# A change to a kernel

A Trainium2 kernel in raw Bass. Each change is traced through the code before it is run; then its result is given, and at the end why.

## The inputs

From the reference program:

~~~python
D_MODEL = 1024
BATCH = 1
SEQ = 256
DEPTH = 2
A_HEADS = 8
A_HEAD_DIM = 64
A_WIDTH = A_HEADS * A_HEAD_DIM
MOBA_BLOCK = 256
MOBA_TOPK = 3
MOBA_Q_CHUNK = 64
REL_BUCKETS = 32
REL_MAX_DIST = 128
S5_WIDTH = D_MODEL - A_WIDTH
S5_GROUP = 16
S5_GROUPS = S5_WIDTH // S5_GROUP
S5_STATE = 64
C_HEADS = 8
C_HEAD_DIM = D_MODEL // C_HEADS
C_WIDTH = C_HEADS * C_HEAD_DIM
C_CONV = 4
C_CHUNK = 64
D_FF = 4 * D_MODEL
N_EVEN = (DEPTH + 1) // 2
N_ODD = DEPTH // 2
DN_ALPHA = (2 * DEPTH) ** 0.25
DN_BETA = (8 * DEPTH) ** -0.25
LN_EPS = 1e-5
RMS_EPS = 1e-6
L2_EPS = 1e-6
NEG_INF = -1e30
kernel_name = 'moba_s5_gated_deltanet_deepnorm_hybrid'
~~~

The reference program's inputs, by name, type and shape:

~~~text
x: float32 [1, 256, 1024]
rel_table: float32 [32, 8]
ev_w_in: float32 [1, 1024, 2048]
ev_w_out: float32 [1, 1024, 1024]
s5_lambda_re: float32 [1, 32, 64]
s5_lambda_im: float32 [1, 32, 64]
s5_b_re: float32 [1, 32, 64, 16]
s5_b_im: float32 [1, 32, 64, 16]
s5_c_re: float32 [1, 32, 16, 64]
s5_c_im: float32 [1, 32, 16, 64]
s5_d: float32 [1, 512]
s5_log_dt: float32 [1, 32]
s5_w_glu: float32 [1, 512, 512]
s5_b_glu: float32 [1, 512]
od_w_in: float32 [1, 1024, 4112]
od_conv_w: float32 [1, 4, 3072]
od_a_log: float32 [1, 8]
od_dt_bias: float32 [1, 8]
od_norm_w: float32 [1, 128]
od_w_out: float32 [1, 1024, 1024]
ln_mix_g: float32 [2, 1024]
ln_mix_b: float32 [2, 1024]
mlp_w1: float32 [2, 1024, 4096]
mlp_w2: float32 [2, 4096, 1024]
ln_ffn_g: float32 [2, 1024]
ln_ffn_b: float32 [2, 1024]
~~~

## The kernel

This version passes the check below. Parts that the changes do not touch are left out, as marked.

~~~python
import math
from contextlib import ExitStack
import concourse.bass as bass
from concourse import mybir
P = 128
SEQ = 256
DM = 1024
TM = SEQ // P
KC = DM // P
NW = 512
AH, AD = 8, 64
AW = AH * AD
SG, SH, SN = 32, 16, 64
SW = SG * SH
NJ = SG // 2
CH, CD, CONV, CK = 8, 128, 4, 64
# ... lines 17 to 19 left out
LN_EPS, RMS_EPS, L2_EPS = 1e-5, 1e-6, 1e-6
# ... lines 21 to 28 left out
RAW, SPL = 8, 4
EV_IN, EV_OUT, GLU = 0, 16, 20
MLP_A = 26
OD_IN = MLP_A + 8 * FB
OD_OUT = OD_IN + 32
# ... lines 34 to 37 left out
LEVELS = 5
HP = P // 2
C_CH = C_LVL + LEVELS * HP
# ... lines 41 to 45 left out
def build(nc, x, rel_table, ev_w_in, ev_w_out, lam_re, lam_im, b_re, b_im, c_re, c_im, s5_d,
# ... lines 47 to 49 left out
    ALU, ACT, AX = mybir.AluOpType, mybir.ActivationFunctionType, mybir.AxisListType
    MUL, ADD, SUB, MAX = ALU.mult, ALU.add, ALU.subtract, ALU.max
    ctx = ExitStack()
    with ctx:
        def sb(name, shape, dt=f32):
            return ctx.enter_context(nc.sbuf_tensor(name, shape, dt))
        def sem(name):
            return ctx.enter_context(nc.semaphore(name))
# ... lines 58 to 71 left out
        arena = sb("arena", [P, 22000])
        ps = ctx.enter_context(nc.psum_tensor("ps", [P, 8, NW], f32))
        ident = cst[:, C_ID:C_ID + P]
        class Carve:
            def __init__(self):
                self.at = 0
            def __call__(self, *shape, rows=P):
                n = int(math.prod(shape))
                v = arena[0:rows, self.at:self.at + n]
# ... lines 81 to 86 left out
        A = Carve()
# ... lines 88 to 90 left out
        tab33 = A(AH, rows=BUCKETS + 1)
# ... lines 92 to 94 left out
        prow = A(P, rows=104)
# ... lines 96 to 100 left out
        ldt = A(2, rows=NJ)
# ... lines 102 to 118 left out
        A = Carve()
        convT = A(24, SEQ)
        kTd, qTd, vTd = convT[:, 0:8, :], convT[:, 8:16, :], convT[:, 16:24, :]
        gate = A(TM, DM)
        dv, kw, kdec = A(TM, CH, CD), A(TM, CH, CD), A(TM, CH, CD)
        NT, intraT = A(TM, CH, P), A(TM, CH, P)
        TT = A(TM, CH, P)
        T = vTd.rearrange("p a (b c) -> p (a b) c", b=2).rearrange("p (m h) c -> p m h c", m=TM)
        XX = lnp[:, 0, :].rearrange("p (a b c) -> p a b c", a=4, b=4)
        dec = A(2, 4, P)
        SM = A(24, TM, CH)
        sm = [SM[:, i] for i in range(24)]
        (BETA, XG, AXX, E1, W1, LW, DD, EQ, GR, EG, NEGEG, EKD, GC, IK, RK, DINV, SSK, SSQ, RQ, BRK2,
# ... lines 132 to 140 stand in the diff
        wba = sb("wba", [P, KC, 16])
        nw = sb("nw", [P, CD])
        wbh = sb("wbh", [P, KC, 16], f32r)
        wbl = sb("wbl", [P, KC, 16], f32r)
        alog = sb("alog", [P, CH])
        dtb = sb("dtb", [P, CH])
        egl = sb("egl", [P, 4, CH])
        scratch = nc.dram_tensor("bias_rows", [AH, GW], f32, kind="Internal").ap()
        loaded = [sem(f"slab_loaded{i}") for i in range(RAW)]
        hi_ready = sem("hi_ready")
        lo_ready = sem("lo_ready")
        slab_used = sem("slab_used")
        s_x = [sem(f"x_loaded{m}") for m in range(TM)]
        acc_ready = sem("acc_ready")
        s_cst, s_small, s_lnp = sem("consts_loaded"), sem("small_loaded"), sem("lnp_loaded")
        s_bias_in, s_bias_out = sem("bias_rows_stored"), sem("bias_loaded")
        s_out = sem("out_stored")
        s_l1 = sem("layer1_small_loaded")
        s_zero, s_c, c_padded, s_ident = sem("pads_cleared"), sem("c_loaded"), sem("c_padded"), sem("ident_loaded")
        dve_ch, act_ch, pool_ch = sem("dve_chain"), sem("act_chain"), sem("pool_chain")
        xt_ps, xt_hi, xt_lo = sem("xt_in_psum"), sem("xt_hi"), sem("xt_lo")
        ln_var, ln_rstd, ln_done = sem("ln_var"), sem("ln_rstd"), sem("ln_done")
        h_row, ht_ps, ht_hi, ht_lo = sem("h_rows"), sem("ht_in_psum"), sem("ht_hi"), sem("ht_lo")
        g_row, t_ps, t_sb = sem("proj_rows"), sem("projT_in_psum"), sem("projT")
        s_tab, s_prow, s_b, s_wba, wb_split = (
            sem("s_tab"), sem("s_prow"), sem("s_b"), sem("s_wba"), sem("wb_split"))
        tab_ready, phases_ready, rot_ready, rot_done, scan_done = (
            sem("tab_ready"), sem("phases_ready"), sem("rot_ready"), sem("rot_done"), sem("scan_done"))
        unrot_sin, unrot_cos, states_ready, h_relu = (
            sem("unrot_sin"), sem("unrot_cos"), sem("states_ready"), sem("h_relu"))
        t_init, tt_ps, tt_sb, t_first, conv_first = (
            sem("tt_init"), sem("tt_ps"), sem("tt_sb"), sem("t_first"), sem("conv_first"))
        gate_w, s5_dt, s5_ang, s5_mag = (
            sem("gate_w"), sem("s5_dt"), sem("s5_ang"), sem("s5_mag"))
        s5_par, par_ps, prow_ps, bias_ps, bias_row_sb = (
            sem("s5_par"), sem("par_ps"), sem("prow_ps"), sem("bias_ps"), sem("bias_row_sb"))
        params_sb, ph_done, b_padded, b_ps, bT_sb = (
            sem("params_sb"), sem("ph_done"), sem("b_padded"), sem("b_ps"), sem("bT_sb"))
        c_ps, cT_sb, x_ps, y_done, y_sum = (
            sem("c_ps"), sem("cT_sb"), sem("x_ps"), sem("y_done"), sem("y_sum"))
        gelu_hi, gelu_lo, z_ps, z_sig, ssm_rows = (
            sem("gelu_hi"), sem("gelu_lo"), sem("z_ps"), sem("z_sig"), sem("ssm_rows"))
        ssm_hi, ssm_lo, att_sc, att_max, att_exp = (
            sem("ssm_hi"), sem("ssm_lo"), sem("att_sc"), sem("att_max"), sem("att_exp"))
        att_pt_ps, att_pt_sb, att_o, att_rows, conv_done = (
            sem("att_pt_ps"), sem("att_pt_sb"), sem("att_o"), sem("att_rows"), sem("conv_done"))
        sq_done, ss_ps, v_silu, t1_ps, g1_row = (
            sem("sq_done"), sem("ss_ps"), sem("v_silu"), sem("t1_ps"), sem("g1_row"))
        ba_ps, ba_sb, gate_exp, cum_ps, cum_exp = (
            sem("ba_ps"), sem("ba_sb"), sem("gate_exp"), sem("cum_ps"), sem("cum_exp"))
        g_ready, dec_in, dec_ready, norm_in, norm_out = (
            sem("g_ready"), sem("dec_in"), sem("dec_ready"), sem("norm_in"), sem("norm_out"))
        kk_ps, nt_ready, rows_ps, rows_sb, nt_ps = (
            sem("kk_ps"), sem("nt_ready"), sem("rows_ps"), sem("rows_sb"), sem("nt_ps"))
        xx_ready, tx_ps, t_done, wt_ps, wt_sb = (
# ... lines 196 to 204 stand in the diff
        def psq(b, n=1):
            return ps[:, b:b + n, :].rearrange("p a b -> p (a b)")
        def in_slab(w, col, k):
            return w[256 * k:256 * k + 256, col:col + NW].rearrange("(a p) n -> p a n", p=P)
        EV_COLS = [3 * AW, 0, AW, 2 * AW]
        OD_COLS = [DM, DM + NW, 0, NW, 2 * DM, 2 * DM + NW, 3 * DM, 3 * DM + NW]
        def hi(act, s, i=0):
# ... lines 212 to 214 left out
            act.activation(whi[:, s % SPL], raw[:, s % RAW], ACT.Copy).then_inc(hi_ready, 1)
        def lo(dve, s, i=0):
            dve.wait_ge(hi_ready, s + 1 + 8 * i)
            dve.tensor_tensor(wlo[:, s % SPL], raw[:, s % RAW], whi[:, s % SPL].bitcast(f32),
                              SUB).then_inc(lo_ready, 1)
        def row_product(pe, s, m, bank, left, k0, first, last):
            lh, ll = left
            q, rows, o = s % SPL, slice(m * P, m * P + P), ps[:, bank, :]
            for kk in range(2):
                a, b = first and kk == 0, last and kk == 1
                pe.matmul(o, lh[:, k0 + kk, rows], whi[:, q, kk, :], start=a, stop=False)
                pe.matmul(o, lh[:, k0 + kk, rows], wlo[:, q, kk, :], start=False, stop=False)
                ins = pe.matmul(o, ll[:, k0 + kk, rows], whi[:, q, kk, :], start=False, stop=b)
# ... lines 228 to 242 left out
        def xt_transposes(pe, m, banks, src):
            for q, bank in enumerate(banks):
                for j in range(4):
                    c = 4 * q + j
                    ins = pe.transpose(ps[:, bank, j * P:j * P + P], src[:, m, c * P:c * P + P], ident)
                ins.then_inc(xt_ps, 1)
        XT_X, XT_ATT, XT_LN0, XT_LN1, XT_GDN, XT_LN2 = 0, 4, 6, 10, 14, 18
        def xt_upper(act, at, m, banks):
            for q, bank in enumerate(banks):
                act.wait_ge(xt_ps, at + q + 1)
                act.activation(xh[:, 4 * q:4 * q + 4, m * P:m * P + P],
                               ps[:, bank, :].rearrange("p (a b) -> p a b", a=4), ACT.Copy).then_inc(xt_hi, 1)
        def xt_lower(dve, at, m, banks):
            for q, bank in enumerate(banks):
                dve.wait_ge(xt_hi, at + q + 1)
                dve.tensor_tensor(xl[:, 4 * q:4 * q + 4, m * P:m * P + P],
                                  ps[:, bank, :].rearrange("p (a b) -> p a b", a=4),
                                  xh[:, 4 * q:4 * q + 4, m * P:m * P + P].bitcast(f32), SUB).then_inc(xt_lo, 1)
        SUM_END = (GLU + 6, MLP_A + 8 * FB, OD_OUT + 8, MLP_B + 8 * FB)
        LAST_HALF = (2, 2, 4, 2)
        def ln_stats(dve, r, m, chain):
            for j in range(2):
# ... lines 265 to 269 left out
                chain(dve.scalar_tensor_tensor(half, half, ALPHA, ps[:, 2 * m + j, :], MUL, ADD))
# ... lines 271 to 273 left out
            chain(dve.tensor_scalar(lnr[:, m:m + 1], lnm[:, m, 1:2], LN_EPS, None, ADD))
            dve.reciprocal(lnr[:, m:m + 1], lnr[:, m:m + 1]).then_inc(ln_var, 1)
        def ln_sqrt(act, r, m):
            act.wait_ge(ln_var, 2 * r + m + 1)
            act.activation(lnr[:, m:m + 1], lnr[:, m:m + 1], ACT.Sqrt).then_inc(ln_rstd, 1)
        def ln_apply(dve, r, m, chain):
# ... lines 280 to 284 left out
            dve.scalar_tensor_tensor(xrow[:, m, :], xrow[:, m, :], lnr[:, m:m + 1], lnp[:, 1, :],
                                     MUL, ADD).then_inc(ln_done, 1)
        def norm_act(act, r, at, s0):
# ... lines 288 to 290 left out
            xt_upper(act, at, 0, (4, 5))
            ln_sqrt(act, r, 1)
            xt_upper(act, at + 2, 1, (6, 7))
        def norm_dve(dve, r, at, chain):
# ... lines 295 to 297 left out
            xt_lower(dve, at, 0, (4, 5))
            ln_apply(dve, r, 1, chain)
            xt_lower(dve, at + 2, 1, (6, 7))
        def norm_pe(pe, r, at, m):
            pe.wait_ge(ln_done, TM * r + m + 1)
            xt_transposes(pe, m, (4 + 2 * m, 5 + 2 * m), xrow)
            pe.wait_ge(xt_lo, at + 2 * m + 2)
        @block.sync
        def _(sp):
# ... lines 307 to 342 left out
            for n in range(2):
                for k in range(4):
                    load(OD_OUT + 4 * n + k, in_slab(od_w_out[0], n * NW, k))
# ... lines 346 to 352 left out
            def chain(ins):
                n[0] += 1
                ins.then_inc(s, 1)
                eng.wait_ge(s, n[0])
# ... lines 357 to 364 left out
        def _(pool):
# ... lines 366 to 369 left out
            pool.sem_inc(s_zero, 1)
# ... lines 371 to 377 left out
            def tables(q):
                j, t = 2 * q, q % 2
                fine = [v[:, j:j + 2, 0:16].unsqueeze(2).to_broadcast([P, 2, 16, 16]) for v in (cost, sint)]
                rough = [v[:, j:j + 2, 16:32].unsqueeze(3).to_broadcast([P, 2, 16, 16]) for v in (cost, sint)]
# ... lines 382 to 392 left out
                pool.tensor_tensor(ts_, ts_, tt, ADD).then_inc(tab_ready, 1)
# ... lines 394 to 409 left out
            for s in range(MLP_A, MLP_A + 4):
                lo(pool, s)
            with pool.Fori(0, FB) as j:
                squares(0, j)
            for s in range(OD_IN, OD_IN + 4):
                lo(pool, s)
            for b in range(4):
                pool.wait_ge(nt_ready, b + 1)
                pair = cst[:, C_PAIR:C_PAIR + P].unsqueeze(1).to_broadcast([P, 4, P])
                chain(pool.tensor_tensor(tile4(TT, b), tile4(NT, b), pair, MUL))
                pool.tensor_tensor(tile4(TT, b), tile4(TT, b), ident.unsqueeze(1).to_broadcast([P, 4, P]),
                                   ADD).then_inc(t_init, 1)
            pool.wait_ge(g1_row, TM * 8)
            for m in range(TM):
# ... lines 424 to 429 stand in the diff
                squares(1, j)
        @block.scalar
        def _(act):
            chain = chained(act, act_ch)
            act.dma_start(ldt, log_dt[0].rearrange("(j g) -> j g", g=2)).then_inc(s_small, 16)
# ... lines 435 to 449 left out
            act.dma_start(alog[:, :], a_log.to_broadcast([P, CH])).then_inc(s_l1, 16)
            act.dma_start(dtb[:, :], dt_bias.to_broadcast([P, CH])).then_inc(s_l1, 16)
            act.dma_start(nw[:, :], norm_w.to_broadcast([P, CD])).then_inc(s_l1, 16)
# ... lines 453 to 459 left out
            for m in range(TM):
                xt_upper(act, XT_X + 2 * m, m, (4 + 2 * m, 5 + 2 * m))
# ... lines 462 to 475 left out
            def rows_out(g, dst):
                for m in range(TM):
                    act.wait_ge(slab_used, EV_IN + 4 * g + 4)
                    act.activation(dst[:, m, :], ps[:, 4 + m, :], ACT.Copy).then_inc(g_row, 1)
            def transposed_out(g, dst, scale):
                act.wait_ge(t_ps, g + 1)
                act.activation(dst.rearrange("p a b -> p (a b)"), psq(2, 2), ACT.Copy,
# ... lines 483 to 491 left out
            act.activation(wbh[:, :, :], wba[:, :, :], ACT.Copy).then_inc(wb_split, 1)
# ... lines 493 to 504 left out
            for h in range(AH):
# ... lines 506 to 517 left out
                act.activation(att_pt, ps[:, 5, 0:GW], ACT.Copy).then_inc(att_pt_sb, 1)
            for m in range(TM):
                xt_upper(act, XT_ATT + m, m, (4 + m,))
            for c in range(4):
                act.wait_ge(y_sum, c + 1)
                chain(act.activation(yT[:, c, :], yT[:, c, :], ACT.Gelu_apprx_tanh))
                act.activation(fh[:, c, :], yT[:, c, :], ACT.Copy).then_inc(gelu_hi, 1)
# ... lines 525 to 530 left out
            for c in range(4):
                act.wait_ge(ssm_rows, c + 1)
                act.activation(xh[:, 4 + c, :], yT[:, c, :], ACT.Copy).then_inc(ssm_hi, 1)
            for s in range(GLU + 4, GLU + 6):
                hi(act, s)
            def lnp_load(g, b):
                for k, w in enumerate((g, b)):
                    act.dma_start(lnp[:, k, :], w.unsqueeze(0).to_broadcast([P, DM])).then_inc(s_lnp, 16)
# ... lines 539 to 547 left out
            def ht_upper(layer, i=0, j0=0):
                for q in range(2):
                    act.wait_ge(ht_ps, 2 * (FB * layer + j0) + q + 1 + 2 * i)
                    act.activation(fh[:, 2 * q:2 * q + 2, :],
                                   ps[:, 6 + q, :].rearrange("p (a b) -> p a b", a=2),
                                   ACT.Copy).then_inc(ht_hi, 1)
# ... lines 554 to 569 left out
            def conv_last_tap(g):
                act.wait_ge(t1_ps, g + 1)
                c0 = OD_COLS[g] // P
                for c in range(4):
                    i = 24 * (CONV - 1) + c0 + c
                    ins = act.activation(convT[:, 4 * g + c, :], ps[:, 2 + c // 2, (c % 2) * SEQ:(c % 2) * SEQ + SEQ],
                                         ACT.Copy, scale=params[:, i:i + 1])
                ins.then_inc(conv_first, 1)
            def conv_silu(g):
# ... lines 579 to 581 left out
                if g < 4:
# ... lines 583 to 585 left out
                    act.activation(sqT, v, ACT.Square).then_inc(sq_done, 1)
                else:
                    ins.then_inc(v_silu, 1)
            def od_rows_out(g):
# ... lines 590 to 592 left out
                for m in range(TM):
                    act.wait_ge(slab_used, OD_IN + 4 * g + 4)
                    if g < 6:
                        act.activation(stage[:, g % 2, m, :], ps[:, b + m, :], ACT.Copy).then_inc(g1_row, 1)
                    else:
                        act.activation(gate[:, m, (g - 6) * NW:(g - 5) * NW], ps[:, b + m, :],
                                       ACT.Silu).then_inc(g1_row, 1)
            for g in range(7):
                hi(act, OD_IN + 4 * (g + 1))
                if g == 1:
                    act.wait_ge(ba_sb, 3)
                    act.activation(sm[LW], sm[W1], ACT.Ln).then_inc(gate_exp, 1)
                hi(act, OD_IN + 4 * (g + 1) + 1)
                if 1 <= g <= 6:
# ... lines 607 to 612 stand in the diff
                    act.activation(sm[BETA], ba_b, ACT.Exp, scale=-1.0).then_inc(gate_exp, 1)
                    act.activation(alog[:, :], alog[:, :], ACT.Exp).then_inc(gate_exp, 1)
                    act.wait_ge(ba_sb, 2)
                    act.activation(sm[E1], sm[AXX], ACT.Exp, scale=-1.0).then_inc(gate_exp, 1)
                if g == 1:
                    act.wait_ge(ba_sb, 4)
                    act.activation(sm[EG], sm[GC], ACT.Exp).then_inc(cum_exp, 1)
                    act.activation(egl[:, :, :].rearrange("p a b -> p (a b)"), ps[:, 1, 64:96],
                                   ACT.Exp).then_inc(cum_exp, 1)
# ... lines 622 to 631 stand in the diff
            od_rows_out(7)
            def out_of_bank(b, dst, s):
                act.activation(tile4(dst, b), ps[:, 4 + b, :].rearrange("p (a b) -> p a b", a=4),
                               ACT.Copy).then_inc(s, 1)
            for b in range(4):
                act.wait_ge(tt_ps, b + 1)
                out_of_bank(b, T, t_first)
            for n in range(4, 4 * LEVELS + 4):
                act.wait_ge(tt_ps, n + 1)
                out_of_bank(n % 4, TT, tt_sb)
            for b in range(4):
                act.wait_ge(wt_ps, b + 1)
                out_of_bank(b, WT, wt_sb)
            for s in range(OD_OUT, OD_OUT + 4):
# ... lines 646 to 660 stand in the diff
            for s in range(OD_OUT + 4, OD_OUT + 8):
                hi(act, s)
            norm_act(act, 2, XT_LN2, MLP_B)
            act.wait_ge(ln_done, TM * 3)
            lnp_load(ln_ffn_g[1], ln_ffn_b[1])
# ... lines 666 to 669 left out
        def _(dve):
            chain = chained(dve, dve_ch)
            dve.wait_ge(s5_dt, 1)
            dtb3 = ldt.unsqueeze(2).to_broadcast([NJ, 2, SN])
# ... lines 674 to 678 left out
            chain(dve.tensor_scalar(nn, th, 1 / TWO_PI, ROUND, MUL, ADD))
            chain(dve.tensor_scalar(nn, nn, ROUND, None, SUB))
            chain(dve.scalar_tensor_tensor(rr, nn, -PI_A, th, MUL, ADD))
            chain(dve.scalar_tensor_tensor(rr, nn, -PI_B, rr, MUL, ADD))
            chain(dve.scalar_tensor_tensor(rr, nn, -PI_C, rr, MUL, ADD))
# ... lines 684 to 687 left out
            chain(dve.tensor_tensor(den, den, th, ADD))
            chain(dve.reciprocal(den, den))
# ... lines 690 to 692 left out
            chain(dve.tensor_scalar(ar1, s2, -2.0, 1.0, MUL, ADD))
# ... lines 694 to 698 left out
            chain(dve.tensor_tensor(th, th, s1, ADD))
# ... lines 700 to 705 left out
            chain(dve.tensor_scalar(par16[:, 3, :], rr, ROUND16, ROUND16, ADD, SUB))
# ... lines 707 to 713 left out
            def perp(k):
                return par[:, k, :].unsqueeze(2).to_broadcast([P, NJ, 32])
            tv = cst[:, C_T:C_T + 32].unsqueeze(1).to_broadcast([P, NJ, 32])
            chain(dve.tensor_tensor(ph, perp(3), tv, MUL))
            for step in range(2):
                chain(dve.tensor_scalar(pr, ph, ROUND, ROUND, ADD, SUB))
                chain(dve.tensor_tensor(ph, ph, pr, SUB))
                if step == 0:
                    chain(dve.tensor_tensor(pr, perp(4), tv, MUL))
                    chain(dve.tensor_tensor(ph, ph, pr, ADD))
            dve.sem_inc(ph_done, 1)
            for m in range(TM):
                xt_lower(dve, XT_X + 2 * m, m, (4 + 2 * m, 5 + 2 * m))
            for s in range(0, 4):
                lo(dve, s)
            dve.wait_ge(s_b, 32)
            dve.wait_ge(s_zero, 1)
            def coef(k):
                return par[:, k, :].unsqueeze(2).to_broadcast([P, NJ, SH])
            for r, (b1, b2, op) in enumerate(((bre, bim, SUB), (bim, bre, ADD))):
                dve.tensor_tensor(btmp, coef(1), b1, MUL)
                chain(dve.tensor_tensor(btm2, coef(2), b2, MUL))
                for g in range(2):
                    rows = slice(SN * g, SN * g + SN)
                    ins = dve.tensor_tensor(bpad[rows, r, :, SH * g:SH * g + SH], btmp[rows], btm2[rows], op)
                chain(ins)
            dve.sem_inc(b_padded, 1)
            for s in range(4, 8):
                lo(dve, s)
            dve.wait_ge(b_ps, 1)
            dve.tensor_copy(bT.rearrange("p a b c -> p (a b c)"), psq(2, 2)).then_inc(bT_sb, 1)
            dve.wait_ge(c_ps, 1)
            dve.tensor_copy(cT[:, 0].rearrange("p b c -> p (b c)"), psq(0))
            dve.tensor_scalar(cT[:, 1].rearrange("p b c -> p (b c)"), psq(1), -1.0, None, MUL).then_inc(cT_sb, 1)
# ... lines 748 to 774 left out
            def unrotate(q):
# ... lines 776 to 778 left out
                dve.tensor_tensor(him, him, sim, ADD).then_inc(states_ready, 1)
            def skip_sum(c):
                dve.wait_ge(y_done, 2 * c + 2)
                dve.scalar_tensor_tensor(yT[:, c, :], uT[:, c, :], params[:, 96 + c:97 + c],
                                         ps[:, 6 + c % 2, 0:SEQ], MUL, ADD).then_inc(y_sum, 1)
# ... lines 784 to 824 left out
            for m in range(TM):
                dve.tensor_tensor(stage[:, 1, m, :].rearrange("p (h d) -> p h d", h=AH),
                                  ps[:, 2 + m, :].rearrange("p (h d) -> p h d", h=AH),
                                  att_rs[:, m, :].unsqueeze(2).to_broadcast([P, AH, AD]),
                                  MUL).then_inc(att_rows, 1)
            for m in range(TM):
                xt_lower(dve, XT_ATT + m, m, (4 + m,))
# ... lines 832 to 834 left out
            for s in range(GLU, GLU + 4):
                lo(dve, s)
# ... lines 837 to 842 left out
            for s in range(GLU + 4, GLU + 6):
                lo(dve, s)
# ... lines 845 to 853 left out
            def mlp(base, layer):
                dve.wait_ge(lo_ready, base + 4)
                for k in range(4, 8):
                    lo(dve, base + k)
                with dve.Fori(0, FB - 1) as j:
                    lo(dve, base + 8, j)
                    lo(dve, base + 9, j)
                    ht_lower(layer, j)
                    lo(dve, base + 10, j)
                    lo(dve, base + 11, j)
                    for k in range(12, 16):
                        lo(dve, base + k, j)
# ... lines 866 to 872 left out
            dve.tensor_copy(ba_b, ba[:, :, 0:CH]).then_inc(ba_sb, 1)
            chain(dve.tensor_tensor(sm[XG], ba[:, :, CH:2 * CH],
                                    dtb[:, :].unsqueeze(1).to_broadcast([P, TM, CH]), ADD))
            chain(dve.tensor_scalar(sm[AXX], sm[XG], -1.0, None, MUL))
            dve.tensor_tensor(sm[AXX], sm[AXX], sm[XG], MAX).then_inc(ba_sb, 1)
            def conv(g):
                dve.wait_ge(conv_first, g + 1)
                c0 = OD_COLS[g] // P
                for tap in range(CONV - 2, -1, -1):
                    d = CONV - 1 - tap
                    for c in range(4):
# ... lines 884 to 886 left out
                        ins = dve.scalar_tensor_tensor(o, src, w, o, MUL, ADD)
# ... lines 888 to 890 left out
            def gates_middle():
                dve.wait_ge(gate_exp, 3)
                chain(dve.tensor_scalar(sm[BETA], sm[BETA], 1.0, None, ADD))
                dve.reciprocal(sm[BETA], sm[BETA])
                dve.tensor_scalar(sm[W1], sm[E1], 1.0, None, ADD).then_inc(ba_sb, 1)
# ... lines 896 to 898 left out
                chain(dve.tensor_tensor(sm[DD], sm[DD], sm[EQ], ADD))
                chain(dve.reciprocal(sm[DD], sm[DD]))
                chain(dve.tensor_tensor(sm[E1], sm[E1], sm[DD], MUL))
            def gates_end():
                dve.wait_ge(gate_exp, 4)
                chain(dve.tensor_tensor(sm[LW], sm[LW], sm[EQ], ADD))
                chain(dve.tensor_tensor(sm[E1], sm[E1], sm[LW], MUL))
                chain(dve.scalar_tensor_tensor(sm[GR], sm[XG], 0.0, sm[E1], MAX, ADD))
                dve.scalar_tensor_tensor(sm[GR], sm[GR], -1.0, alog[:, :].unsqueeze(1).to_broadcast([P, TM, CH]),
# ... lines 908 to 913 left out
            def norms():
                dve.wait_ge(ss_ps, 4)
                ss = ps[:, 0, 0:32].rearrange("p (c m) -> p m c", m=TM)
                dve.tensor_scalar(sm[SSK], ss[:, :, 0:CH], L2_EPS, None, ADD)
                chain(dve.tensor_scalar(sm[SSQ], ss[:, :, CH:2 * CH], L2_EPS, None, ADD))
                dve.reciprocal(sm[SSQ], sm[SSQ])
                chain(dve.reciprocal(sm[IK], sm[SSK]))
                dve.tensor_tensor(sm[BRK2], sm[BETA], sm[IK], MUL).then_inc(norm_in, 1)
            for g in range(7):
# ... lines 923 to 928 stand in the diff
                lo(dve, OD_IN + 4 * (g + 1) + 2)
                if g == 1:
                    sums_out()
# ... lines 932 to 938 stand in the diff
                m, h0, base = b // 2, 4 * (b % 2), 3 * (b % 2)
                dve.wait_ge(kk_ps, b + 1)
                if b >= 2:
                    dve.wait_ge(nt_ready, b - 1)
                for h in range(4):
                    ins = dve.scalar_tensor_tensor(dec[:, b % 2, h, :], ps[:, base, h * P:h * P + P],
                                                   sm[GC][:, m, h0 + h:h0 + h + 1], negm, SUB, ADD)
                ins.then_inc(dec_in, 1)
            def decayed(b):
                m, h0, base = b // 2, 4 * (b % 2), 3 * (b % 2)
                dve.wait_ge(dec_ready, b + 1)
                for h in range(4):
                    dve.scalar_tensor_tensor(intraT[:, m, h0 + h, :], ps[:, base + 2, h * P:h * P + P],
                                             sm[RK][:, m, h0 + h:h0 + h + 1], dec[:, b % 2, h, :], MUL, MUL)
                for h in range(4):
                    ins = dve.scalar_tensor_tensor(NT[:, m, h0 + h, :], ps[:, base + 1, h * P:h * P + P],
                                                   sm[BRK2][:, m, h0 + h:h0 + h + 1], dec[:, b % 2, h, :], MUL, MUL)
                ins.then_inc(nt_ready, 1)
            decay_logs(0)
            dve.wait_ge(cum_exp, 3)
            dve.tensor_tensor(sm[BRK], sm[BETA], sm[RK], MUL)
# ... lines 960 to 969 stand in the diff
                dve.wait_ge(rows_ps, 2 * m + 1)
                dve.tensor_tensor(dv[:, m], psq(0, 2).rearrange("p (a b) -> p a b", a=CH),
                                  rowb(sm[DINV], m), MUL).then_inc(rows_sb, 1)
                dve.wait_ge(rows_ps, 2 * m + 2)
                kr = psq(2 + 2 * m, 2).rearrange("p (a b) -> p a b", a=CH)
                dve.tensor_tensor(kw[:, m], kr, rowb(sm[NEGEG], m), MUL)
                dve.tensor_tensor(kdec[:, m], kr, rowb(sm[EKD], m), MUL).then_inc(rows_sb, 1)
            def mask_level(lev):
                c = C_LVL + (lev - 1) * HP
                mask = cst[:, c:c + HP].unsqueeze(1).to_broadcast([P, 4, HP])
                for b in range(4):
                    dve.wait_ge(nt_ps, 4 * lev + b - 3)
                    dve.tensor_tensor(XX[:, b], ps[:, b, 0:SEQ].rearrange("p (a b) -> p a b", a=4), mask,
                                      MUL).then_inc(xx_ready, 1)
            mask_level(1)
            for lev in range(1, LEVELS + 1):
                for b in range(4):
                    dve.wait_ge(tx_ps, 4 * lev + b - 3)
                    t = left(tile4(T, b), lev)
# ... lines 989 to 1036 stand in the diff
            norm_dve(dve, 2, XT_LN2, chain)
            mlp(MLP_B, 1)
            for m in range(TM):
                ln_stats(dve, 3, m, chain)
                ln_apply(dve, 3, m, chain)
        @block.tensor
        def _(pe):
# ... lines 1044 to 1059 left out
            for m in range(TM):
                pe.wait_ge(s_x[m], 16)
                xt_transposes(pe, m, (4 + 2 * m, 5 + 2 * m), xrow)
# ... lines 1063 to 1071 left out
            pe.wait_ge(xt_lo, 4)
# ... lines 1073 to 1090 left out
            def inputs(q):
# ... lines 1092 to 1097 left out
                for jj in range(2):
                    i = 2 * (q % 2) + jj
                    rows = slice(32 * i, 32 * i + 32)
                    for r in range(2):
                        ins = pe.matmul(ps[:, jj, r * SEQ:r * SEQ + SEQ], bT[rows, r, c, :], uT[rows, c, :],
# ... lines 1103 to 1165 left out
            pe.wait_ge(xt_lo, XT_LN0)
# ... lines 1167 to 1230 left out
            for m in range(TM):
                rows = slice(m * P, m * P + P)
                for k in range(KC):
                    o = ps[:, 1, 16 * m:16 * m + 16]
                    pe.matmul(o, xh[:, k, rows], wbh[:, k, :], start=k == 0, stop=False)
                    pe.matmul(o, xh[:, k, rows], wbl[:, k, :], start=False, stop=False)
                    ins = pe.matmul(o, xl[:, k, rows], wbh[:, k, :], start=False, stop=k == KC - 1)
            ins.then_inc(ba_ps, 1)
            def od_project(g, ks):
                b = 4 + 2 * (g % 2)
                if g >= 2 and ks[0] == 0:
                    pe.wait_ge(g1_row, TM * (g - 1))
                for k in ks if g else ():
                    slab_product(pe, OD_IN + 4 * g + k, (b, b + 1), left_x, 2 * k, k == 0, k == 3)
# ... lines 1245 to 1274 left out
            for g in range(7):
                od_project(g, (0, 1))
# ... lines 1277 to 1280 left out
                od_project(g, (2, 3))
                if 2 <= g <= 5:
                    lengths(g - 2)
            def kk_products(b):
                m, h0, base = b // 2, 4 * (b % 2), 3 * (b % 2)
                rows = slice(m * P, m * P + P)
                if b == 0:
                    pe.wait_ge(conv_done, 6)
                    pe.wait_ge(norm_in, 1)
# ... lines 1290 to 1294 left out
                for h in range(4):
                    c = slice(h * P, h * P + P)
                    pe.matmul(ps[:, base, c], sm[GR][:, m, h0 + h:h0 + h + 1].to_broadcast([P, P]), up,
                              start=True, stop=True)
                    pe.matmul(ps[:, base + 1, c], kTd[:, h0 + h, rows], kTd[:, h0 + h, rows], start=True, stop=True)
                    ins = pe.matmul(ps[:, base + 2, c], kTd[:, h0 + h, rows], qTd[:, h0 + h, rows],
                                    start=True, stop=True)
                ins.then_inc(kk_ps, 1)
            def rows_of(src, m, bank):
                for h in range(CH):
# ... lines 1305 to 1312 stand in the diff
            kk_products(3)
            od_project(7, (2,))
            pe.wait_ge(nt_ready, 4)
            pe.wait_ge(v_silu, 2)
            rows_of(vTd, 0, 0)
            rows_of(kTd, 0, 2)
            od_project(7, (3,))
            pe.wait_ge(rows_sb, 1)
            rows_of(vTd, 1, 0)
            rows_of(kTd, 1, 4)
# ... lines 1323 to 1334 left out
            def level_second(lev, b):
                pe.wait_ge(xx_ready, 4 * lev + b - 3)
                if lev > 1:
                    pe.wait_ge(tt_sb, 4 * lev + b - 7)
                for h in range(4):
                    ins = pe.matmul(ps[:, b, SEQ + h * HP:SEQ + h * HP + HP], tile4(TT, b)[:, h, :], XX[:, b, h, :],
                                    start=True, stop=True)
                ins.then_inc(tx_ps, 1)
            for b in range(4):
# ... lines 1344 to 1348 left out
                transposed(TT, b)
            for b in range(4):
                level_first(1, b)
            for lev in range(1, LEVELS + 1):
                for b in range(4):
                    level_second(lev, b)
                for b in range(4):
                    pe.wait_ge(t_done, 4 * lev + b - 3)
                    if lev > 1:
                        pe.wait_ge(tt_sb, 4 * lev + b - 7)
# ... lines 1359 to 1405 stand in the diff
            out_slabs(0, 0)
            pe.wait_ge(o_rows, TM)
            xt_transposes(pe, 1, (4, 5), gate)
            pe.wait_ge(xt_lo, XT_GDN + 4)
            out_slabs(0, 1)
# ... lines 1411 to 1413 left out
def constant_tile():
# ... lines 1415 to 1417 left out
    same = i // CK == j // CK
# ... lines 1419 to 1423 left out
    for lev in range(1, LEVELS + 1):
# ... lines 1425 to 1427 left out
    for n in range(2):
        c[:, C_CH + n * P:C_CH + n * P + P] = i // CK == n
# ... lines 1430 to 1470 left out
~~~

## The check

Each version is built for the chip and then run in the instruction-level simulator with its race detector on. The run must end, and the outputs must be finite and agree with the reference within bounds. A version can fail by a data race, a semaphore race, a deadlock, NaN or inf, wrong values, a read of memory that it has not written, or a refusal by the build. The simulator fills memory that was never written with NaN and refuses most reads of bytes that still belong to an earlier tile. The race detector takes semaphore waits and drains, with what follows from them, as order. Queue order serves between TensorE's matmuls and transposes, except in the row-tile case below; on another engine it does not order a compute instruction's write after an earlier compute instruction's read, whatever the distance. It also counts as data races, when nothing orders them, two engines on one PSUM bank and 32-partition quadrant, reads included; two matmuls from different row tiles of one tiling mode into one bank and quadrant; and two Pool instructions in which different Q7 cores both read or both write the same 16 partitions, the cores being counted from each operand's start partition. A wait on an engine's compute instruction covers its earlier compute instructions. Most reads of SBUF or PSUM bytes last written under another tensor's name are refused, padding included.

## Change 1, to the kernel above

~~~diff
--- before.py
+++ after.py
@@ -132,9 +132,9 @@
          BRK, CC, BB) = range(23)
         ba_b = sm[BB]
         WT = T
-        vnew = kw
+        vnew = kTd.rearrange("p a (b c) -> p (a b) c", b=2).rearrange("p (m h) c -> p m h c", m=TM)
         S = [None, NT[:, 0], NT[:, 1], lnp[:, 1, :].rearrange("p (a b) -> p a b", a=CH)]
-        obuf = XX.rearrange("p a b c -> p (a b c)")
+        obuf = [XX.rearrange("p a b c -> p (a b c)"), kdec[:, 0].rearrange("p a b -> p (a b)")]
         sqT = kdec[:, 0].rearrange("p a b -> p (a b)").rearrange("p (a b) -> p a b", a=4)
         def osq(m):
             return intraT[:, m].rearrange("p a b -> p (a b)")
@@ -196,9 +196,9 @@
             sem("xx_ready"), sem("tx_ps"), sem("t_done"), sem("wt_ps"), sem("wt_sb"))
         v_ps, vnew_done, kv_ps, s_ready, o2_ps = (
             sem("v_ps"), sem("vnew_done"), sem("kv_ps"), sem("s_ready"), sem("o2_ps"))
-        o2_sb, o_sum, o_sq, rms_in, rms_out = (
-            sem("o2_sb"), sem("o_sum"), sem("o_sq"), sem("rms_in"), sem("rms_out"))
-        o_rows = sem("o_rows")
+        o2_sb, o_state, o_sum, o_sq, rms_in, rms_out = (
+            sem("o2_sb"), sem("o_state"), sem("o_sum"), sem("o_sq"), sem("rms_in"), sem("rms_out"))
+        o_rows, s_scaled = sem("o_rows"), sem("states_scaled")
         block = ctx.enter_context(nc.Block())
         def bc(ap, shape):
             return ap.to_broadcast(shape)
@@ -424,6 +424,13 @@
                 g3 = gate[:, m, :].rearrange("p (h d) -> p h d", h=CH)
                 ins = pool.tensor_tensor(g3, g3, nw[:, :].unsqueeze(1).to_broadcast([P, CH, CD]), MUL)
             ins.then_inc(gate_w, 1)
+            for n in (1, 2):
+                for hh in range(2):
+                    heads = slice(4 * hh, 4 * hh + 4)
+                    pool.wait_ge(s_ready, 2 * n + hh - 1)
+                    pool.tensor_tensor(S[n + 1][:, heads, :], S[n][:, heads, :],
+                                       egl[:, n, heads].unsqueeze(2).to_broadcast([P, 4, CD]),
+                                       MUL).then_inc(s_scaled, 1)
             for s in range(MLP_B, MLP_B + 4):
                 lo(pool, s)
             with pool.Fori(0, FB) as j:
@@ -607,6 +614,11 @@
                     conv_last_tap(g - 1)
                 for k in (2, 3):
                     hi(act, OD_IN + 4 * (g + 1) + k)
+                if g == 6:
+                    act.wait_ge(norm_in, 1)
+                    act.activation(sm[RK], sm[IK], ACT.Sqrt).then_inc(norm_out, 1)
+                    act.activation(sm[DINV], sm[SSK], ACT.Sqrt).then_inc(norm_out, 1)
+                    act.activation(sm[RQ], sm[SSQ], ACT.Sqrt).then_inc(norm_out, 1)
                 od_rows_out(g)
                 if g == 0:
                     act.wait_ge(ba_sb, 1)
@@ -622,10 +634,6 @@
                     act.activation(sm[EKD], sm[EKD], ACT.Exp).then_inc(cum_exp, 1)
                 if g >= 1:
                     conv_silu(g - 1)
-            act.wait_ge(norm_in, 1)
-            act.activation(sm[RK], sm[IK], ACT.Sqrt).then_inc(norm_out, 1)
-            act.activation(sm[DINV], sm[SSK], ACT.Sqrt).then_inc(norm_out, 1)
-            act.activation(sm[RQ], sm[SSQ], ACT.Sqrt).then_inc(norm_out, 1)
             for b in range(4):
                 act.wait_ge(dec_in, b + 1)
                 act.activation(dec[:, b % 2], dec[:, b % 2], ACT.Exp).then_inc(dec_ready, 1)
@@ -646,15 +654,12 @@
                 hi(act, s)
             for m in range(TM):
                 act.wait_ge(o2_ps, m + 1)
-                if m:
-                    act.wait_ge(o_rows, m)
-                act.activation(obuf, psq(6, 2), ACT.Copy).then_inc(o2_sb, 1)
+                act.activation(obuf[m], psq(6, 2), ACT.Copy).then_inc(o2_sb, 1)
                 act.wait_ge(o_sum, m + 1)
-                act.activation(osq(m), obuf, ACT.Square).then_inc(o_sq, 1)
+                act.activation(osq(m), obuf[m], ACT.Square).then_inc(o_sq, 1)
                 act.wait_ge(rms_in, m + 1)
                 act.activation(sm[CC][:, m, :], sm[CC][:, m, :], ACT.Sqrt).then_inc(rms_out, 1)
-                if m == 0:
-                    xt_upper(act, XT_GDN, 0, (6, 7))
+            xt_upper(act, XT_GDN, 0, (2, 3))
             act.wait_ge(o_rows, TM)
             lnp_load(ln_mix_g[1], ln_mix_b[1])
             xt_upper(act, XT_GDN + 2, 1, (4, 5))
@@ -923,6 +928,8 @@
                 lo(dve, OD_IN + 4 * (g + 1))
                 if g == 1:
                     gates_end()
+                if g == 6:
+                    norms()
                 lo(dve, OD_IN + 4 * (g + 1) + 1)
                 if g >= 1:
                     conv(g - 1)
@@ -932,7 +939,6 @@
                 lo(dve, OD_IN + 4 * (g + 1) + 3)
                 if g == 0:
                     gates_middle()
-            norms()
             negm = cst[:, C_NEG:C_NEG + P]
             dve.wait_ge(norm_out, 3)
             def decay_logs(b):
@@ -960,10 +966,13 @@
             dve.tensor_tensor(sm[EKD], sm[EKD], sm[RK], MUL)
             dve.tensor_scalar(sm[NEGEG], sm[EG], -1.0, None, MUL)
             chain(dve.tensor_scalar(sm[RQ], sm[RQ], CD ** -0.5, None, MUL))
-            for b in range(4):
-                if b < 3:
-                    decay_logs(b + 1)
-                decayed(b)
+            decay_logs(1)
+            decayed(0)
+            decayed(1)
+            decay_logs(2)
+            decay_logs(3)
+            decayed(2)
+            decayed(3)
             def rowb(v, m):
                 return v[:, m, :].unsqueeze(2).to_broadcast([P, CH, CD])
             for m in range(TM):
@@ -989,48 +998,72 @@
                     dve.tensor_tensor(t, t, half_bank(b, 1, lev), SUB).then_inc(t_done, 1)
                 if lev < LEVELS:
                     mask_level(lev + 1)
-            for s in range(OD_OUT, OD_OUT + 4):
-                lo(dve, s)
-            for n in range(4):
+            def new_values(n):
                 m, rows = n // 2, slice(CK * (n % 2), CK * (n % 2) + CK)
-                if n == 3:
-                    xt_lower(dve, XT_GDN, 0, (6, 7))
-                dve.wait_ge(v_ps, n + 1)
-                dve.tensor_tensor(vnew[rows, m], psq(0, 2)[rows].rearrange("p (a b) -> p a b", a=CH),
-                                  sm[BRK][rows, m, :].unsqueeze(2).to_broadcast([CK, CH, CD]),
-                                  MUL).then_inc(vnew_done, 1)
-                if n < 3:
-                    s4 = S[n + 1]
+                for hh in range(2):
+                    heads = slice(4 * hh, 4 * hh + 4)
+                    dve.wait_ge(v_ps, 2 * n + hh + 1)
+                    dve.tensor_tensor(vnew[rows, m, heads], ps[rows, hh, :].rearrange("p (a b) -> p a b", a=4),
+                                      sm[BRK][rows, m, heads].unsqueeze(2).to_broadcast([CK, 4, CD]),
+                                      MUL).then_inc(vnew_done, 1)
+            def next_state(n):
+                for hh in range(2):
+                    s4 = S[n + 1][:, 4 * hh:4 * hh + 4, :]
+                    kv = ps[:, 2 + hh, :].rearrange("p (a b) -> p a b", a=4)
+                    dve.wait_ge(kv_ps, 2 * n + hh + 1)
                     if n:
-                        chain(dve.tensor_tensor(s4, S[n], egl[:, n, :].unsqueeze(2).to_broadcast([P, CH, CD]), MUL))
-                    dve.wait_ge(kv_ps, n + 1)
-                    kv = psq(2, 2).rearrange("p (a b) -> p a b", a=CH)
-                    if n:
+                        dve.wait_ge(s_scaled, 2 * n + hh - 1)
                         dve.tensor_tensor(s4, s4, kv, ADD).then_inc(s_ready, 1)
                     else:
                         dve.tensor_copy(s4, kv).then_inc(s_ready, 1)
-                if n % 2:
-                    rr_ = slice(0, P) if m else slice(CK, P)
-                    nr = P if m else CK
-                    dve.wait_ge(o2_sb, m + 1)
-                    chain(dve.tensor_tensor(osq(m)[rr_].rearrange("p (a b) -> p a b", a=CH),
-                                            psq(4, 2)[rr_].rearrange("p (a b) -> p a b", a=CH),
-                                            sm[EG][rr_, m, :].unsqueeze(2).to_broadcast([nr, CH, CD]), MUL))
-                    chain(dve.tensor_tensor(obuf[rr_], obuf[rr_], osq(m)[rr_], ADD))
-                    dve.sem_inc(o_sum, 1)
-                    dve.wait_ge(o_sq, m + 1)
-                    cc, rq = sm[CC][:, m, :], sm[RQ][:, m, :]
-                    chain(dve.reduce_sum(cc, osq(m).rearrange("p (a b) -> p a b", a=CH), AX.X))
-                    chain(dve.tensor_tensor(cc, cc, rq, MUL))
-                    chain(dve.tensor_tensor(cc, cc, rq, MUL))
-                    chain(dve.tensor_scalar(cc, cc, 1.0 / CD, RMS_EPS, MUL, ADD))
-                    dve.reciprocal(cc, cc).then_inc(rms_in, 1)
-                    dve.wait_ge(rms_out, m + 1)
-                    chain(dve.tensor_tensor(cc, cc, rq, MUL))
-                    ob3 = obuf.rearrange("p (a b) -> p a b", a=CH)
-                    chain(dve.tensor_tensor(ob3, ob3, cc.unsqueeze(2).to_broadcast([P, CH, CD]), MUL))
-                    dve.wait_ge(gate_w, 1)
-                    dve.tensor_tensor(gate[:, m, :], gate[:, m, :], obuf, MUL).then_inc(o_rows, 1)
+            def out_state_part(m):
+                rr_, nr = (slice(0, P), P) if m else (slice(CK, P), CK)
+                dve.wait_ge(o2_ps, m + 1)
+                dve.tensor_tensor(osq(m)[rr_].rearrange("p (a b) -> p a b", a=CH),
+                                  psq(4, 2)[rr_].rearrange("p (a b) -> p a b", a=CH),
+                                  sm[EG][rr_, m, :].unsqueeze(2).to_broadcast([nr, CH, CD]), MUL).then_inc(o_state, 1)
+            def out_sum(m):
+                rr_ = slice(0, P) if m else slice(CK, P)
+                dve.wait_ge(o_state, m + 1)
+                dve.wait_ge(o2_sb, m + 1)
+                dve.tensor_tensor(obuf[m][rr_], obuf[m][rr_], osq(m)[rr_], ADD).then_inc(o_sum, 1)
+            def out_norm(m):
+                dve.wait_ge(o_sq, m + 1)
+                cc, rq = sm[CC][:, m, :], sm[RQ][:, m, :]
+                chain(dve.reduce_sum(cc, osq(m).rearrange("p (a b) -> p a b", a=CH), AX.X))
+                chain(dve.tensor_tensor(cc, cc, rq, MUL))
+                chain(dve.tensor_tensor(cc, cc, rq, MUL))
+                chain(dve.tensor_scalar(cc, cc, 1.0 / CD, RMS_EPS, MUL, ADD))
+                dve.reciprocal(cc, cc).then_inc(rms_in, 1)
+            def out_gate(m):
+                cc, rq = sm[CC][:, m, :], sm[RQ][:, m, :]
+                ob3 = obuf[m].rearrange("p (a b) -> p a b", a=CH)
+                dve.wait_ge(gate_w, 1)
+                chain(dve.tensor_tensor(gate[:, m, :], gate[:, m, :], obuf[m], MUL))
+                dve.wait_ge(rms_out, m + 1)
+                chain(dve.tensor_tensor(cc, cc, rq, MUL))
+                g3 = gate[:, m, :].rearrange("p (a b) -> p a b", a=CH)
+                dve.tensor_tensor(g3, g3, cc.unsqueeze(2).to_broadcast([P, CH, CD]), MUL).then_inc(o_rows, 1)
+            new_values(0)
+            for s in range(OD_OUT, OD_OUT + 2):
+                lo(dve, s)
+            next_state(0)
+            new_values(1)
+            lo(dve, OD_OUT + 2)
+            next_state(1)
+            out_state_part(0)
+            new_values(2)
+            lo(dve, OD_OUT + 3)
+            next_state(2)
+            out_sum(0)
+            new_values(3)
+            out_norm(0)
+            out_state_part(1)
+            out_sum(1)
+            out_gate(0)
+            out_norm(1)
+            out_gate(1)
+            xt_lower(dve, XT_GDN, 0, (2, 3))
             xt_lower(dve, XT_GDN + 2, 1, (4, 5))
             for s in range(OD_OUT + 4, OD_OUT + 8):
                 lo(dve, s)
@@ -1305,8 +1338,8 @@
                     ins = pe.transpose(ps[:, bank + h // 4, (h % 4) * P:(h % 4) * P + P],
                                        src[:, h, m * P:m * P + P], ident)
                 ins.then_inc(rows_ps, 1)
+            od_project(7, (0,))
             kk_products(0)
-            od_project(7, (0,))
             kk_products(1)
             od_project(7, (1,))
             kk_products(2)
@@ -1359,47 +1392,73 @@
                     transposed(T, b)
                     if lev < LEVELS:
                         level_first(lev + 1, b)
+            def values_inside(n, hh):
+                m, rows = n // 2, slice(CK * (n % 2), CK * (n % 2) + CK)
+                if n:
+                    pe.wait_ge(vnew_done, 2 * n + hh - 1)
+                for k in range(4):
+                    h = 4 * hh + k
+                    ins = pe.matmul(ps[rows, hh, k * P:k * P + P], TT[:, m, h, rows], dv[:, m, h, :],
+                                    start=k == 0 or n == 0, stop=n == 0)
+                if n == 0:
+                    ins.then_inc(v_ps, 1)
+            def values_state(n, hh):
+                m, rows = n // 2, slice(CK * (n % 2), CK * (n % 2) + CK)
+                pe.wait_ge(s_ready, 2 * n + hh - 1)
+                for k in range(4):
+                    h = 4 * hh + k
+                    ins = pe.matmul(ps[rows, hh, k * P:k * P + P], WT[:, m, h, rows], S[n][:, h, :],
+                                    start=False, stop=k == 3)
+                ins.then_inc(v_ps, 1)
+            def query_state(n, hh):
+                rows = slice(CK * (n % 2), CK * (n % 2) + CK)
+                for h in range(4 * hh, 4 * hh + 4):
+                    pe.matmul(ps[rows, 4 + hh, (h % 4) * P:(h % 4) * P + P],
+                              qTd[:, h, CK * n:CK * n + CK], S[n][:, h, :], start=True, stop=True)
+            def key_values(n, hh):
+                m, rows = n // 2, slice(CK * (n % 2), CK * (n % 2) + CK)
+                pe.wait_ge(vnew_done, 2 * n + hh + 1)
+                for h in range(4 * hh, 4 * hh + 4):
+                    ins = pe.matmul(ps[:, 2 + hh, (h % 4) * P:(h % 4) * P + P], kdec[rows, m, h, :],
+                                    vnew[rows, m, h, :], start=True, stop=True)
+                ins.then_inc(kv_ps, 1)
+            def intra_values(m):
+                if m:
+                    pe.wait_ge(o2_sb, m)
+                for h in range(CH):
+                    ins = pe.matmul(ps[:, 6 + h // 4, (h % 4) * P:(h % 4) * P + P], intraT[:, m, h, :],
+                                    vnew[:, m, h, :], start=True, stop=True)
+                ins.then_inc(o2_ps, 1)
+            pe.wait_ge(tt_sb, 4 * LEVELS)
+            for hh in range(2):
+                values_inside(0, hh)
             for b in range(4):
-                pe.wait_ge(tt_sb, 4 * LEVELS - 3 + b)
                 for h in range(4):
                     ins = pe.matmul(ps[:, 4 + b, h * P:h * P + P], tile4(kw, b)[:, h, :], tile4(TT, b)[:, h, :],
                                     start=True, stop=True)
                 ins.then_inc(wt_ps, 1)
             pe.wait_ge(wt_sb, 4)
-            for n in range(4):
-                m, par_ = n // 2, n % 2
-                rows = slice(CK * par_, CK * par_ + CK)
-                for h in range(CH):
-                    o = ps[rows, h // 4, (h % 4) * P:(h % 4) * P + P]
-                    if n and h == 0:
-                        pe.wait_ge(s_ready, n)
-                        pe.wait_ge(vnew_done, n)
-                    ins = pe.matmul(o, TT[:, m, h, rows], dv[:, m, h, :], start=True, stop=n == 0)
-                    if n:
-                        ins = pe.matmul(o, WT[:, m, h, rows], S[n][:, h, :], start=False, stop=True)
-                ins.then_inc(v_ps, 1)
-                if n:
-                    if n == 2:
-                        pe.wait_ge(o_sum, 1)
-                    for h in range(CH):
-                        ins = pe.matmul(ps[rows, 4 + h // 4, (h % 4) * P:(h % 4) * P + P],
-                                        qTd[:, h, CK * n:CK * n + CK], S[n][:, h, :], start=True, stop=True)
-                pe.wait_ge(vnew_done, n + 1)
+            for hh in range(2):
+                key_values(0, hh)
+            for n in range(1, 4):
+                for hh in range(2):
+                    values_inside(n, hh)
+                for hh in range(2):
+                    values_state(n, hh)
+                if n == 2:
+                    pe.wait_ge(o_state, 1)
+                for hh in range(2):
+                    query_state(n, hh)
+                if n < 3:
+                    for hh in range(2):
+                        key_values(n, hh)
                 if n == 3:
-                    pe.wait_ge(xt_lo, XT_GDN + 2)
-                if n < 3:
-                    for h in range(CH):
-                        ins = pe.matmul(ps[:, 2 + h // 4, (h % 4) * P:(h % 4) * P + P], kdec[rows, m, h, :],
-                                        vnew[rows, m, h, :], start=True, stop=True)
-                    ins.then_inc(kv_ps, 1)
-                if n == 2:
-                    pe.wait_ge(o_rows, 1)
-                    xt_transposes(pe, 0, (6, 7), gate)
-                if par_:
-                    for h in range(CH):
-                        ins = pe.matmul(ps[:, 6 + h // 4, (h % 4) * P:(h % 4) * P + P], intraT[:, m, h, :],
-                                        vnew[:, m, h, :], start=True, stop=True)
-                    ins.then_inc(o2_ps, 1)
+                    pe.wait_ge(vnew_done, 8)
+                if n % 2:
+                    intra_values(n // 2)
+            pe.wait_ge(o_rows, 1)
+            xt_transposes(pe, 0, (2, 3), gate)
+            pe.wait_ge(xt_lo, XT_GDN + 2)
             def out_slabs(n, m):
                 four_slabs(pe, OD_OUT + 4 * n, m, [(2 * m + n, 2 * k, k == 0, k == 3) for k in range(4)],
                            left_x, acc_ready)
~~~

### Trace

1. Hunks, in order.
 - Aliases: `vnew` moves from `kw` to the `kTd` part of `convT`; `obuf` becomes a pair, `XX` (`lnp[:, 0]`) and `kdec[:, 0]`.
 - Semaphores: `o_state` and `s_scaled` added.
 - Pool: scales `S[1]` into `S[2]` and `S[2]` into `S[3]` by `egl`, per half of the heads.
 - ACT: three `norm_out` square roots move into trip g=6; `obuf[m]` used; GDN upper transposes read banks 2, 3 after the loop.
 - DVE: `norms()` moves into trip g=6; `decay_logs`/`decayed` reordered; the chunk loop is split into functions with half-head counts.
 - PE: `od_project(7,(0,))` precedes `kk_products(0)`; the chunk loop is split by bank half; GDN transposes go to banks 2, 3.

2. Alias shapes. `kTd` is [P,8,256]; the rearrange gives [P,16,128], then [P,2,8,128], as `T` does on `vTd`. Who still reads `kTd` when DVE first writes `vnew`? PE reads it in `kk_products` and `rows_of`, all before `values_inside(0, hh)`, which increments `v_ps`; DVE does `dve.wait_ge(v_ps, 2 * n + hh + 1)`. Closed. `kw` now stays untouched for the `WT` products.

3. `obuf[1]` is `kdec[:, 0]`. PE reads it in `key_values(0)` and `(1)`; ACT writes it after `act.wait_ge(o2_ps, 2)`, incremented by later PE instructions. `obuf[0]` is `XX`, whose last PE reads in `level_second` precede `o2_ps` 1. Dropping the `o_rows` wait for m=1 is covered by the second buffer.

4. Early `norms()`. It waits for `ss_ps` 4. PE issues `lengths(3)` at g=5, and its squares come from `conv_silu(3)` on ACT at g=4, after DVE `conv(3)` at g=4. DVE reaches `norms` at g=6, so the inputs come from earlier trips. ACT at g=6 waits `norm_in` 1 after its `hi` calls and `conv_last_tap(5)`; DVE calls `norms` before `lo(OD_IN+29)` and needs only `hi` of slab 28 by then. No cycle shows. Bank 0 is next printed as written by `kk_products(0)`, which waits `norm_in`. PE lines 1277 to 1280 are left out; the printed `conv_last_tap` reads its product from banks 2 and 3.

5. `od_project(7,(0,))` earlier: it waits `g1_row` 12, from `od_rows_out(5)`, so banks 6, 7 are read out. Slab 28 has its `lo` before `norms` on DVE. It does not need `kk_products(0)`.

6. Decay order: `decay_logs` 0, 1, `decayed` 0, 1, `decay_logs` 2, 3, `decayed` 2, 3. `decay_logs(2)` waits `nt_ready` 1 and `(3)` waits 2; both increments are issued before. `dec[:, b % 2]` is reused only after those waits. `decayed(1)` no longer stands behind `decay_logs(2)`, so the requirement is weaker and any wait of `kk_products(2)` or `(3)` for `nt_ready` 1 or 2 is met.

7. Accumulation in banks 0, 1. For n=0 every matmul has `start` true and is complete. For n≥1 only k=0 has `start=k == 0`. Do k=1..3 add to stale data? The Trainium skill's PSUM page says the first matmul clears the bits of the whole 2 KiB bank over the quadrants written, and a matmul without the flag overwrites where the bit is clear. Rows are 64 wide, two whole quadrants; all four k use the same bank `hh` and rows, so k=1..3 overwrite. `values_state` then adds with `start=False`. Between the two only bank 1-hh receives a start, so no partial sum loses its bits. Values are right.

8. Counts of `v_ps`/`vnew_done`. `v_ps`: n=0 gives 1, 2; n=1 gives 3, 4; n=3 gives 7, 8; DVE waits exactly those. `values_inside(1,0)` waits `vnew_done` 1, `(1,1)` waits 2, `(3,1)` waits 6: each is the previous read of that bank. Before n=0, PE has waited `t_done` 17 to 20, so DVE is done with banks 0 to 3, and `tt_sb` 20.

9. `key_values` contracts over 64 partitions, rows 0-63 for n=0, 2 and 64-127 for n=1. Are two row tiles in flight in bank 2? `key_values(1,0)` waits `vnew_done` 3, which DVE issues after `next_state(0)` has waited `kv_ps` 1 and 2. `key_values(2,0)` waits 5, after `next_state(1)`. Ordered, and the DVE reads of banks 2, 3 are covered too. The GDN transposes into 2, 3 wait `o_rows` 1, after `next_state(2)`.

10. Pool states. Waits: n=1 at `s_ready` 1, 2; n=2 at 3, 4. DVE `next_state(1)` waits `s_scaled` 1, 2, `next_state(2)` waits 3, 4. No cycle: Pool needs only the preceding state. Pool writes `NT[:, 1]`, which Pool itself read in the `t_init` loop; queue order would not suffice, but `t_init`, PE's transposes, `t_done`, `kv_ps` and `s_ready` lead back to Pool. `lnp[:, 1]` was last read by DVE in `ln_apply`, before `s_ready` 3. `egl` comes from ACT, and DVE waited `cum_exp` 3 first. All operands are SBUF starting at partition 0, legal for Pool.

11. Banks 4, 5: `query_state(1)` follows `wt_sb` 4. `out_state_part(0)` waits `o2_ps` 1, after that query; `query_state(2)` waits `o_state` 1. `out_state_part(1)` reads all rows after `o2_ps` 2. Transposes of m=1 into 4, 5 wait `o_rows` 2. Banks 6, 7: `intra_values(1)` waits `o2_sb` 1. `vnew[:, 0]` is fully written, since `key_values(1,1)` waits `vnew_done` 4; m=1 waits 8.

12. DVE-ACT interplay. DVE: `out_sum(0)`, `new_values(3)`, `out_norm(0)`, `out_state_part(1)`. ACT m=0 needs `o_sum` 1 and `rms_in` 1, both before DVE waits on `o2_sb` 2. PE's n=3 needs `s_ready` 6 and `vnew_done` 8, before `out_state_part(1)`. No cycle. `osq(0)` overwrites `intraT[:, 0]` only after `o2_ps` 1; `out_sum` waits `o_state` for its own read. `out_gate` multiplies gate, output and factor in another order, the same product; the in-place steps are chained.

13. Tail: ACT `xt_upper(XT_GDN, 0)` waits `xt_ps`, which PE issues after `o_rows` 1; DVE's `xt_lower` comes after `out_gate(1)`; PE's `xt_lo` wait is then met. `out_slabs(0, 1)` uses bank 2 after `xt_lo` confirmed its readers. `lnp_load` waits `o_rows` 2, behind the last `S[3]` reads through `o2_ps`, ACT's last `obuf[0]` read through `o_sq`, and DVE's own in `out_gate(0)`.

14. No fault was found. The riskiest new access is Pool's write of `S[n + 1]` over `NT` and `lnp`, closed by `pool.wait_ge(s_ready, 2 * n + hh - 1)`. Next is the shared-bank accumulation, closed by `start=k == 0`. What remains is the left-out PE lines. A pass is forecast.

Verdict before the run: it passes the check (chance of passing: 85 in 100).

### Result

The version passed the check.

## Why change 1 passed

A near version failed with a data race:

~~~text
RaceCondition: Single-core race (core 0)
WRITE(arena) without proper synchronization with prior op READ(arena) which is PE instruction #2280, but this WRITE is only synchronized with PE instructions through #2275.
Prior Instruction I-4655 :  PE Matmult out=[dt.float32@ps_set+2048:[[4096, 128], [1, 128]]] in=[dt.float32@arena_set+18432:[[22000, 128], [1, 128]], dt.float32@arena_set+10240:[[22000, 128], [1, 128]]] start_tensor_calc=True stop_tensor_calc=True tile_size=(128, 128) tile_position=(0, 0) 
[cut]
~~~

From that version to this one:

~~~diff
--- before.py
+++ after.py
@@ -133,5 +133,5 @@
         ba_b = sm[BB]
         WT = T
-        vnew = kw
+        vnew = kTd.rearrange("p a (b c) -> p (a b) c", b=2).rearrange("p (m h) c -> p m h c", m=TM)
         S = [None, NT[:, 0], NT[:, 1], lnp[:, 1, :].rearrange("p (a b) -> p a b", a=CH)]
         obuf = [XX.rearrange("p a b c -> p (a b c)"), kdec[:, 0].rearrange("p a b -> p (a b)")]
~~~

`vnew` is where this most easily breaks. In the older kernel it aliased `kw`, and DVE's first `vnew` write was safe because the only `v_ps` increments came after the whole `kw` by `TT` loop on the same TensorE queue.

The change moves `values_inside(0, hh)` ahead of that loop, so `dve.wait_ge(v_ps, 2 * n + hh + 1)` can be met before the `kw` reads. The near version kept `vnew = kw`, and its message fits. Output offset 2048 is bank 4 at 512 floats a bank. Input offset 10240 is `kw`, after `convT` 6144, `gate` 2048 and `dv` 2048; 18432 is `TT`. That is the first product into `ps[:, 4 + b, ...]`.

PE is covered only through #2275 and the read is #2280. Likely #2275 ends `values_inside(0, 0)`, the four matmuls of `values_inside(0, 1)` follow, and the unprinted writer is DVE's first `new_values(0)` write.

The passing line puts `vnew` on `kTd`, whose printed TensorE reads, in `kk_products` and `rows_of`, precede `v_ps`. The deciding rule, from the check's terms, is that a wait on an engine's compute instruction covers it and that engine's earlier compute instructions, never later ones.

On a chip. No chip run of this version is shown, and a pass in the simulator leaves that open.

The trace in hindsight. The forecast was right. Step 2 decided it: it ties DVE's first `vnew` write to `v_ps`, places the `kTd` reads before it, and notes that `kw` "now stays untouched for the `WT` products", which is the race of the near version.

Recounted: `v_ps` 1 to 8, `vnew_done` waits 1, 2 and 6, `g1_row` 12, `t_done` 17 to 20, `s_scaled` 1 to 4.

Step 14 ranks Pool's write over `NT` and `lnp` as the riskiest, although the near failure lay in the alias of step 2. Steps 4 and 6 leaned partly on left-out PE lines; the pass settles those doubts for the simulator.

To carry over. When the producer that increments a semaphore is moved ahead of other reads on its queue, check every buffer whose overwrite waits on that semaphore: the wait no longer covers the reads now issued after the increment.
